# A change to a kernel

A Trainium2 kernel in raw Bass. Each change is traced through the code before it is run; then its result is given, and at the end why.

## The inputs

From the reference program:

~~~python
D_MODEL = 1024
BATCH = 1
SEQ = 1024
DEPTH = 1
N_META = 16
RWKV_HEADS = 8
HEAD_SIZE = 64
RWKV_WIDTH = RWKV_HEADS * HEAD_SIZE
CONV_GROUPS = 8
CONV_WIDTH = D_MODEL // 2
CONV_K = 3
DECAY_LORA = 64
AAA_LORA = 64
GATE_LORA = 128
N_EXPERTS = 32
TOP_K = 4
D_FF = D_MODEL
SWIGLU_ALPHA = 1.702
SWIGLU_LIMIT = 7.0
MOE_BLOCK = 128
NORM_EPS = 1e-5
LNX_EPS = 64e-5
IN_COLS = 3 * RWKV_WIDTH + 3 * CONV_WIDTH + 2 * D_MODEL
kernel_name = "hybrid_rwkv7_shortconv_moe_block"
_drawn_inputs = setup_inputs
def setup_inputs(seed: int = 0) -> dict:
    key = jax.random.key(seed)
    ks = iter(jax.random.split(key, 48))
    f32 = jnp.float32
    R, C, D = RWKV_WIDTH, CONV_WIDTH, D_MODEL
    def nrm(shape, scale):
        return scale * jax.random.normal(next(ks), shape, f32)
    def uni(shape):
        return jax.random.uniform(next(ks), shape, f32, 0.2, 0.8)
    n = jnp.arange(R, dtype=f32) / (R - 1)
    w0_base = (-6.5 + 5.0 * n ** 0.85)[None, :]
    return {
        "x": nrm((BATCH, SEQ, D), 1.0),
        "meta_tokens": nrm((N_META, D), 1.0),
        "ln1_g": 1.0 + nrm((DEPTH, D), 0.01),
        "w_in": nrm((DEPTH, D, IN_COLS), D ** -0.5),
        "mu_r": uni((DEPTH, R)),
        "mu_k": uni((DEPTH, R)),
        "mu_v": uni((DEPTH, R)),
        "mu_w": uni((DEPTH, D)),
        "mu_a": uni((DEPTH, D)),
        "mu_g": uni((DEPTH, D)),
        "w0": w0_base + nrm((DEPTH, R), 0.1),
        "w_w1": nrm((DEPTH, D, DECAY_LORA), D ** -0.5),
        "w_w2": nrm((DEPTH, DECAY_LORA, R), 0.1 * DECAY_LORA ** -0.5),
        "a0": nrm((DEPTH, R), 0.1),
        "w_a1": nrm((DEPTH, D, AAA_LORA), D ** -0.5),
        "w_a2": nrm((DEPTH, AAA_LORA, R), AAA_LORA ** -0.5),
        "w_g1": nrm((DEPTH, D, GATE_LORA), D ** -0.5),
        "w_g2": nrm((DEPTH, GATE_LORA, R), GATE_LORA ** -0.5),
        "k_k": 0.85 + nrm((DEPTH, R), 0.05),
        "k_a": 1.0 + nrm((DEPTH, R), 0.05),
        "r_k": nrm((DEPTH, R), 0.1),
        "lnx_g": 1.0 + nrm((DEPTH, R), 0.01),
        "lnx_b": nrm((DEPTH, R), 0.01),
        "w_o_rwkv": nrm((DEPTH, R, D), R ** -0.5),
        "conv_w": nrm((DEPTH, CONV_K, C), CONV_K ** -0.5),
        "w_o_conv": nrm((DEPTH, C, D), C ** -0.5),
        "w_o": nrm((DEPTH, D, D), D ** -0.5),
        "ln2_g": 1.0 + nrm((DEPTH, D), 0.01),
        "w_router": nrm((DEPTH, D, N_EXPERTS), D ** -0.5),
        "b_router": nrm((DEPTH, N_EXPERTS), 0.01),
        "w_e_gate": nrm((DEPTH, N_EXPERTS, D, D_FF), D ** -0.5),
        "b_e_gate": nrm((DEPTH, N_EXPERTS, D_FF), 0.01),
        "w_e_up": nrm((DEPTH, N_EXPERTS, D, D_FF), D ** -0.5),
        "b_e_up": nrm((DEPTH, N_EXPERTS, D_FF), 0.01),
        "w_e_down": nrm((DEPTH, N_EXPERTS, D_FF, D), D_FF ** -0.5),
        "b_e_down": nrm((DEPTH, N_EXPERTS, D), 0.01),
        "lnf_g": 1.0 + nrm((D,), 0.01),
    }
def setup_inputs(seed=0):
    import zlib
    import numpy as np
    out = dict(_drawn_inputs(seed))
    spreads = {}
    factors = {'mu_w': 8.0,
     'w_w1': 6.143,
     'w_w2': 4.264,
     'lnx_g': 13.944,
     'lnx_b': 13.353,
     'b_e_gate': 23.103,
     'b_e_up': 29.151,
     'b_e_down': 53.166,
     'lnf_g': 154.469,
     'ln2_g': 3.18,
     'b_router': 2.936}
    for name, (base, spread) in spreads.items():
        noise = np.random.default_rng([zlib.crc32(name.encode()), seed]).standard_normal(out[name].shape)
        drawn = base * np.exp(spread * noise) if base else spread * noise
        out[name] = jnp.asarray(drawn.astype(out[name].dtype))
    for name, factor in factors.items():
        out[name] = (out[name] * factor).astype(out[name].dtype)
    return out
~~~

## The kernel

This version passes the check below. Parts that the changes do not touch are left out, as marked.

~~~python
from contextlib import ExitStack
import concourse.bass as bass
from concourse import mybir
class Plan:
    def __init__(self, nc, at):
        self.nc, self.at = nc, at
    def __call__(self, name, shape, dt=mybir.dt.float32):
        size = 4
        for n in shape[1:]:
            size *= n
        t = self.nc.alloc_sbuf_tensor_at(name, shape, dt, offset=self.at)
        self.at += (size + 31) // 32 * 32
        return t[(slice(None),) * len(shape)]
def mixing_program(nc, ctx, a, bank, keep, shared):
    f32 = mybir.dt.float32
    f32r = mybir.dt.float32r
    u32 = mybir.dt.uint32
    ALU = mybir.AluOpType
    ACT = mybir.ActivationFunctionType
    AX = mybir.AxisListType
    D = 1024
    META = 16
    TOK = 1040
    NT = 10
    TP = TOK // NT
    KT = D // 128
    RW = 512
    NJ = RW // 128
    HS = 64
    NCH = 4
    CH = TOK // NCH
    NU = 2 * NT
    NB = NU // 4
    LEVELS = 7
    EPS = 1e-5
    LNX_EPS = 64e-5
    DECAY = 0.6065306597126334
    def sem(name):
        return ctx.enter_context(nc.semaphore(name))
# ... lines 40 to 43 left out
    START = shared['start']
    wk = Plan(nc, START)
    AT = wk("AT", [TP, NU, 4, TP])
# ... lines 47 to 53 left out
    X = wk("X", [TP, NU, 128])
# ... lines 55 to 57 left out
    S = wk("S", [128, NT + 1, HS])
    U = Plan(nc, START + 4 * NU * 4 * TP)("U", [TP, NU, HS])
# ... lines 60 to 126 left out
    bh = com("bh", [128, TOK])
    kh = com("kh", [128, TOK])
    ring_lo = Plan(nc, ring_at)("ring_lo", [128, 3, KT, 128], f32r)
    xm_hi = Plan(nc, J0)("xm_hi", [128, KT, TOK], f32r)
# ... lines 131 to 134 left out
    WO_EARLY = 6
# ... lines 136 to 145 left out
    def wo_raw(q):
        return wo_early[:, q, :] if q < WO_EARLY else wo_late[:, q - WO_EARLY, :]
    def wo_lo(q):
        return wo_early_lo[:, q, :] if q < WO_EARLY else wo_late_lo[:, q - WO_EARLY, :]
    shared.update(mT=mT, wo_hi=wo_hi, wo_raw=wo_raw, wo_lo=wo_lo, m_hi=m_hi, m_lo=m_lo, WO_EARLY=WO_EARLY,
                  after_hi=wk.at + 4 * KT * D, after_wo=wo.at, rt_end=early_at)
    VEC = {}
# ... lines 153 to 158 left out
    JV = {name: i for i, name in enumerate(('mu_r', 'mu_k', 'mu_v', 'w0', 'a0', 'k_k', 'k_a', 'r_k', 'lnx_g', 'lnx_b'))}
    def pj(name):
        return vj[:, JV[name]:JV[name] + 1]
    TA = 'bkav'
    Y_BANK = (0, 1, 7)
    PE_J = ([('z', c) for c in range(NCH)] + [('p', 'r', 0), ('p', 'r', 1)] + [('n', c) for c in range(NCH)]
# ... lines 165 to 167 left out
    STEPS = [(l, b) for l in range(1, LEVELS) for b in range(NB)]
# ... lines 169 to 180 left out
    ACT_J = ([('p', 'k', c) for c in range(NCH)] + [(x, c) for c in range(NCH) for x in 'za'] + ['sq', 'E1', 'E2', 'E0', ('p', 'r', 0), ('p', 'r', 1)]
# ... lines 182 to 186 left out
    DVE_J = (['k_d', 'k', 'kkr'] + [('cs', c) for c in range(NT)]
             + ['csx', 'km', 'kmod', 'nmax', 'nrec', 'kk', 'at', 'ba', 'bh', 'kh', 'pc', 'r_d', 'r', 'rkb', 'rt', 'v_d', 'v']
             + [('A', u) for u in range(NU)] + [('T', 0, b) for b in range(NB)])
    for i in range(len(STEPS) + 1):
# ... lines 191 to 199 left out
    POOL_J = ['vj', 'w2', 'wg2', 'rows', 'cols'] + [(x, b) for b in range(NB) for x in ('M0', 'R0')]
    class Order:
        def __init__(self, sem, labels):
            self.sem, self.labels, self.next = sem, {x: i for i, x in enumerate(labels)}, 0
            assert len(self.labels) == len(labels)
        def done(self, eng, label, j, passed=None):
            eng.wait_ge(self.sem, j * len(self.labels) + self.labels[label] + 1)
            if passed is not None:
                eng.sem_inc(passed, 1)
        def mark(self, ins, label):
            assert self.labels[label] == self.next, label
            self.next = (self.next + 1) % len(self.labels)
            ins.then_inc(self.sem, 1)
    pe_j = Order(sem("pe_j"), PE_J)
    act_j = Order(sem("act_j"), ACT_J)
    dve_j = Order(sem("dve_j"), DVE_J)
# ... lines 216 to 257 left out
    def cols(w, c0, n=128):
        return w[:, bass.ds(c0, n)].rearrange("(k p) c -> p k c", p=128)
    def x_tile(t):
        if t == 0:
            return [((0, META), a['meta_tokens']), ((META, TP), a['x'][0:TP - META, :])]
        return [((0, TP), a['x'][TP * t - META:TP * (t + 1) - META, :])]
# ... lines 264 to 271 left out
        def load(i, c0):
            sp.dma_start(ring[:, i, :, :], cols(w_in, c0)).then_inc(ring_in[i], 16)
# ... lines 274 to 299 left out
        def load_gate(d, into, arrived, i):
            if i < 2:
                sp.dma_start(into[:, i, :, :], cols(w_in, d * 128 + 6 * RW + D * i)).then_inc(arrived[i], 16)
            else:
                sp.dma_start(into[:, 2, 0:4, :], cols(a['w_o_rwkv'], d * 128)).then_inc(arrived[2], 16)
                sp.dma_start(into[:, 2, 4:8, :], cols(a['w_o_conv'], d * 128)).then_inc(arrived[2], 16)
        def load_gates(d, into, arrived):
            for i in range(3):
                load_gate(d, into, arrived, i)
# ... lines 309 to 328 left out
        def step(ins):
            n[0] += 1
            ins.then_inc(pool_c, 1)
            pool.wait_ge(pool_c, n[0])
        def select(out, op, base, pattern, cm, fill):
            step(nc.gpsimd.affine_select(out=out, in_=out, compare_op=op, fill=fill, base=base, pattern=pattern,
                                         channel_multiplier=cm))
# ... lines 336 to 347 left out
        m0 = [[-2, 64], [0, 2]]
        select(m0t, ALU.is_ge, 0, m0, 1, 0.0)
        select(m0t, ALU.is_ge, 0, [[2, 64], [0, 2]], -1, 0.0)
        select(m0t, ALU.is_gt, 0, [[0, 64], [1, 2]], 0, 0.0)
        for l in range(1, LEVELS - 1):
            b = 2 << l
            h = b // 2
            v = mlev[:, l, :]
            pat = [[-b, 128 // b], [0, b]]
            select(v, ALU.is_ge, -h, pat, 1, 0.0)
            select(v, ALU.is_gt, b, [[b, 128 // b], [0, b]], -1, 0.0)
            select(v, ALU.is_gt, h, [[0, 128 // b], [-1, b]], 0, 0.0)
        for c in range(NCH):
            pool.wait_ge(xnT_done, 2 * min(NT, -(-CH * (c + 1) // TP)))
            if c >= 2:
                pool.wait_ge(mix_done, 2 * (c - 1))
            first = 1 if c == 0 else 0
            if first:
                nc.gpsimd.tensor_scalar(dx[:, 0, :, 0:1], xnT[:, :, 0:1], -1.0, None, ALU.mult).then_inc(dx_done, 1)
            nc.gpsimd.tensor_tensor(dx[:, c % 2, :, first:], xnT[:, :, CH * c + first - 1:CH * (c + 1) - 1],
                                    xnT[:, :, CH * c + first:CH * (c + 1)], ALU.subtract).then_inc(dx_done, 1)
        pool.wait_ge(vec_done, 1)
        pool.wait_ge(w2_in, 48)
        with pool.Fori(0, NJ) as j:
            pool.wait_ge(col_free, j + 1)
            pool.sem_inc(pool_passed, 1)
            pool_j.mark(nc.gpsimd.tensor_copy(vj[:, 0:10], vec[:, VEC['mu_r']:VEC['mu_r'] + 40].rearrange(
                "p (a k) -> p a k", k=4)[:, :, bass.ds(j, 1)].rearrange("p a k -> p (a k)")), 'vj')
            pool_j.mark(nc.gpsimd.tensor_copy(w2j[:, :], w2[:, bass.ds(j * 128, 128)]), 'w2')
            pool_j.mark(nc.gpsimd.tensor_copy(wg2j[:, :], wg2[:, bass.ds(j * 128, 128)]), 'wg2')
            for b in range(NB):
                dve_j.done(pool, ('A', 4 * b + 3), j, pool_passed)
                if b == 0:
                    pool_j.mark(nc.gpsimd.memset(Rw[96:128, :, :], 0.0), 'rows')
                    pool_j.mark(nc.gpsimd.memset(Rw[0:96, :, TP:128], 0.0), 'cols')
                    pool_j.done(pool, 'cols', j, pool_passed)
                part = slice(4 * b, 4 * b + 4)
                pool_j.mark(nc.gpsimd.tensor_tensor(Tm[:, part, :], AT[:, part, 0, :], m0t[:, 0:TP].unsqueeze(1).to_broadcast([TP, 4, TP]),
                                                    ALU.mult), ('M0', b))
                pool_j.done(pool, ('M0', b), j, pool_passed)
                pool_j.mark(nc.gpsimd.tensor_tensor(Rm[:, part, :], Tm[:, part, :], ident[0:TP, 0:TP].unsqueeze(1).to_broadcast([TP, 4, TP]),
                                                    ALU.add), ('R0', b))
    def evac_groups():
        return ((0, 4), (4, 8), (8, 10))
    def on_scalar(act):
        for t in range(NT):
            act.wait_ge(x_got[t], 16 * len(x_tile(t)))
            if t:
                act.wait_ge(sq0_done, t)
            nc.scalar.activation(junk[:, :], x_in[:, t, :], ACT.Square, accum_out=ss[:, t:t + 1]).then_inc(sq0_done, 1)
            act.wait_ge(sq0_done, t + 1)
            act.wait_ge(dve_c, 6)
            nc.scalar.activation(rstd[:, t:t + 1], ss[:, t:t + 1], ACT.Sqrt, bias=eps_t[0:TP, :], scale=1.0 / D
                                 ).then_inc(std0_done, 1)
            if t == 1:
                act.wait_ge(vec_ps, 1)
                nc.scalar.activation(vec[:, :], bank[7][:, 0:84], ACT.Copy).then_inc(vec_done, 1)
        for c in range(NCH):
            t = slice(CH * c, CH * (c + 1))
            act.wait_ge(lora_ps, 2 * c + 1)
            nc.scalar.activation(lw[0:64, t], bank[c % 2][0:64, 0:CH], ACT.Tanh).then_inc(lora_done, 1)
            nc.scalar.activation(lw[64:128, t], bank[c % 2][64:128, 0:CH], ACT.Copy).then_inc(lora_done, 1)
            act.wait_ge(lora_ps, 2 * c + 2)
            nc.scalar.activation(lg[:, t], bank[6 + c % 2][:, 0:CH], ACT.Sigmoid).then_inc(lora_done, 1)
        with act.Fori(0, NJ) as j:
            act.wait_ge(col_free, j + 1)
            pool_j.done(act, 'vj', j)
            def project_out(x, c, bk):
                act_j.mark(nc.scalar.activation(pb[:, 'rkv'.index(x), 2 + CH * c:2 + CH * (c + 1)], bank[bk][:, 0:CH], ACT.Copy),
                           ('p', x, c))
            for c in range(NCH):
                act.wait_ge(k_ps, j * NCH + c + 1)
                project_out('k', c, 2 + c)
            for c in range(NCH):
                pe_j.done(act, ('z', c), j)
                act_j.mark(nc.scalar.activation(sg[:, CH * c:CH * (c + 1)], bank[c % 2][:, 0:CH], ACT.Sigmoid,
                                                bias=pj('w0')), ('z', c))
                act_j.mark(nc.scalar.activation(a_t[:, CH * c:CH * (c + 1)], bank[6 + c % 2][:, 0:CH], ACT.Sigmoid,
                                                bias=pj('a0')), ('a', c))
            dve_j.done(act, 'kkr', j)
            act_j.mark(nc.scalar.activation(nrm[:, :], kk[:, :], ACT.Square), 'sq')
            dve_j.done(act, 'csx', j)
            act_j.mark(nc.scalar.activation(e1[:, :], cs[:, :], ACT.Exp, scale=-DECAY), 'E1')
            act_j.mark(nc.scalar.activation(e2[:, :], cs[:, :], ACT.Exp, scale=DECAY), 'E2')
            act_j.mark(nc.scalar.activation(e0[:, :], tmp[:, :], ACT.Exp, scale=-DECAY), 'E0')
            for c in range(NCH):
                if c == 2:
                    pe_j.done(act, ('n', NCH - 1), j)
                    for b in range(NCH):
                        act_j.mark(nc.scalar.activation(nrm[:, CH * b:CH * (b + 1)], bank[4 + b][:, 0:CH], ACT.Sqrt), ('n', b))
                pe_j.done(act, ('p', 'r', c), j)
                project_out('r', c, c % 2)
            for c in range(NCH):
                pe_j.done(act, ('p', 'v', c), j)
                project_out('v', c, c % 2)
            dve_j.done(act, 'v', j)
            q = 0
            for x in TA:
                for g, (g0, g1) in enumerate(evac_groups()):
                    pe_j.done(act, ('t', x, g), j)
                    src = bank[2 + q % 2][0:TP, 0:128 * (g1 - g0)]
                    if x == 'a':
                        dst = X[:, 2 * g0:2 * g1, 0:HS]
                        src = src.rearrange("p (u n) -> p u n", n=HS)
                    else:
                        dst = dict(v=Vt, b=Bt, k=Kt)[x][:, g0:g1, :]
                        src = src.rearrange("p (c n) -> p c n", n=128)
                    act_j.mark(nc.scalar.activation(dst, src, ACT.Copy), ('t', x, g))
                    q += 1
            for g, (g0, g1) in enumerate(((0, 8), (8, 16), (16, 20))):
                pe_j.done(act, ('xa', g), j)
                act_j.mark(nc.scalar.activation(X[:, g0:g1, HS:128], bank[2 + g % 2][0:TP, 0:HS * (g1 - g0)].rearrange(
                    "p (u n) -> p u n", n=HS), ACT.Copy), ('xa', g))
            for b in range(NB):
                pe_j.done(act, ('X', LEVELS - 2, b), j)
                act_j.mark(nc.scalar.activation(Tm[:, 4 * b:4 * b + 4, :], bank[6 + b % 2][0:TP, 0:4 * TP].rearrange(
                    "p (u n) -> p u n", n=TP), ACT.Copy), ('T', LEVELS - 2, b))
            for g, (g0, g1) in enumerate(evac_groups()):
                pe_j.done(act, ('xc', g), j)
                act_j.mark(nc.scalar.activation(x1t[:, g0:g1, :], bank[4 + g % 2][:, 0:TP * (g1 - g0)].rearrange(
                    "p (c n) -> p c n", n=TP), ACT.Copy), ('xc', g))
            for g in range(5):
                pe_j.done(act, ('xb', g), j)
                act_j.mark(nc.scalar.activation(X[:, 4 * g:4 * g + 4, :], bank[6 + g % 2][0:TP, :].rearrange(
                    "p (u n) -> p u n", n=128), ACT.Copy), ('xb', g))
            for g, (g0, g1) in enumerate(evac_groups()):
                pe_j.done(act, ('y', g), j)
                act_j.mark(nc.scalar.activation(y_t[:, TP * g0:TP * g1], bank[Y_BANK[g]][:, 0:TP * (g1 - g0)], ACT.Copy),
                           ('y', g))
            dve_j.done(act, ('yc', NCH - 1), j)
            act_j.mark(nc.scalar.activation(tmp[:, :], y_t[:, :], ACT.Square), 'ysq')
            for c in range(NCH):
                pe_j.done(act, ('var', c), j)
                act_j.mark(nc.scalar.activation(nrm[:, CH * c:CH * (c + 1)], bank[4 + c % 2][:, 0:CH], ACT.Sqrt,
                                                bias=epsx_t[:, :], scale=1.0 / HS), ('var', c))
        def tokens_hi(c):
            nc.scalar.activation(xm_hi[:, :, CH * c:CH * (c + 1)], xnT[:, :, CH * c:CH * (c + 1)], ACT.Copy
                                 ).then_inc(xm_hi_done, 1)
        def weights_hi(i, arrived):
            act.wait_ge(ring_in[i], arrived)
            nc.scalar.activation(ring_hi[:, i, :, :], ring[:, i, :, :], ACT.Copy).then_inc(ring_hi_done, 1)
        def weights2_hi(i, arrived):
            act.wait_ge(ring2_in[i], arrived)
            nc.scalar.activation(ring2_hi[i][:, :, :], ring2[:, i, :, :], ACT.Copy).then_inc(ring2_hi_done, 1)
        act.wait_ge(col_free, NJ + 1)
        tokens_hi(0)
        weights_hi(0, 16 * NJ + 16)
        weights_hi(1, 16 * NJ + 16)
        for c in range(1, NCH):
            tokens_hi(c)
        with act.Fori(0, NJ) as j:
            for i in range(3):
                act.wait_ge(conv_step, j * 6 + 6)
                for c in range(NCH):
                    act.wait_ge(conv_ps, j * 12 + 4 * i + c + 1)
                    nc.scalar.activation(cpb[:, i, 2 + CH * c:2 + CH * (c + 1)], bank[c % 2][:, 0:CH], ACT.Copy
                                         ).then_inc(conv_ev, 1)
                if i == 0:
                    weights_hi(2, j * 16 + 16 * NJ + 16)
                else:
                    weights_hi(i - 1, j * 16 + 16 * NJ + 32)
        def gate_steps(dd, last):
            for s in range(2):
                for c in range(NCH):
                    b = c % 2
                    act.wait_ge(gate_mul, dd * 24 + 12 * s + 3 * c + 3)
                    act.wait_ge(gate_ps, dd * 8 + 4 * s + c + 1)
                    for m in range(2):
                        nc.scalar.activation(gt[:, b, m, :], bank[4 * b + m][:, 0:CH], ACT.Sigmoid).then_inc(gate_sig, 1)
                    if c in (1, 2):
                        if s == 0:
                            weights2_hi(c - 1, dd * 16 + 16)
                        elif not last:
                            weights_hi(c - 1, dd * 16 + 32 * NJ + 32)
        with act.Fori(0, KT // 2 - 1) as dd:
            gate_steps(dd, False)
        gate_steps(KT // 2 - 1, True)
    def on_vector(dve):
        def xnT_copy(t):
            dve.wait_ge(xnT_ps, t + 1)
            for h in range(2):
                nc.vector.tensor_tensor(xnT[:, 4 * h:4 * h + 4, TP * t:TP * (t + 1)],
                                        bank[2 * (t % 2) + h][:, 0:4 * TP].rearrange("p (k t) -> p k t", k=4),
                                        vec[:, VEC['ln1_g'] + 4 * h:VEC['ln1_g'] + 4 * h + 4].unsqueeze(2).to_broadcast(
                                            [128, 4, TP]), ALU.mult).then_inc(xnT_done, 1)
        nc.vector.memset(eps_t[:, :], EPS).then_inc(dve_c, 1)
        nc.vector.memset(zero, 0.0).then_inc(dve_c, 1)
        nc.vector.memset(epsx_t[:, :], LNX_EPS).then_inc(dve_c, 1)
        nc.vector.memset(pc[:, 3:4], 0.0).then_inc(dve_c, 1)
        nc.vector.memset(ones_t[:, :], 1.0).then_inc(dve_c, 1)
        nc.vector.memset(pc[:, 1:2], 0.0).then_inc(col_free, 1)
# ... lines 539 to 564 left out
        def tt(label, out, a_, b_, op):
            dve_j.mark(nc.vector.tensor_tensor(out, a_, b_, op), label)
        def stt(label, out, in0, s, in1, op0, op1):
            dve_j.mark(nc.vector.scalar_tensor_tensor(out=out, in0=in0, scalar=s, in1=in1, op0=op0, op1=op1), label)
        def chunks(x):
            return x.rearrange("p (c t) -> p c t", t=TP)
        with dve.Fori(0, NJ) as j:
            nc.vector.memset(pb[:, :, 0:2], 0.0).then_inc(pbz, 1)
            dve.wait_ge(pbz, j + 1)
            def shift_mix(x, dst):
                i = 'rkv'.index(x)
                act_j.done(dve, ('p', x, NCH - 1), j)
                tt(x + '_d', dst[:, :], pb[:, i, 1:TOK + 1], pb[:, i, 2:TOK + 2], ALU.subtract)
                dve_j.done(dve, x + '_d', j)
                stt(x, dst[:, :], dst[:, :], pj('mu_' + x), pb[:, i, 2:TOK + 2], ALU.mult, ALU.add)
# ... lines 580 to 604 left out
            tt('bh', bh[:, :], tmp[:, :], e2[:, :], ALU.mult)
            tt('kh', kh[:, :], k_t[:, :], e2[:, :], ALU.mult)
            dve_j.mark(nc.vector.tensor_copy(pc[:, :], chunks(e1[:, :])[:, :, TP - 1]), 'pc')
            shift_mix('r', r_t)
# ... lines 609 to 618 left out
            def transpose_blocks(l, b):
                if l == 0:
                    pool_j.done(dve, ('R0', b), j)
                else:
                    dve_j.done(dve, ('R', l, b), j)
                dve_j.mark(nc.vector.transpose(Tw[:, 4 * b:4 * b + 4, :].rearrange("p u n -> p (u n)"),
                                               Rw[:, 4 * b:4 * b + 4, :].rearrange("p u n -> p (u n)")), ('T', l, b))
# ... lines 626 to 662 left out
            dve_j.mark(nc.vector.tensor_copy(S[:, 1, :], np_[:, 0, :]), ('S', 0))
# ... lines 664 to 696 left out
        def tokens_lo(c):
            dve.wait_ge(xm_hi_done, c + 1)
            t = slice(CH * c, CH * (c + 1))
            nc.vector.tensor_tensor(xm_lo[:, :, t], xnT[:, :, t], xm_hi[:, :, t].bitcast(f32), ALU.subtract
                                    ).then_inc(xm_lo_done, 1)
        def weights_lo(i, n):
            dve.wait_ge(ring_hi_done, n)
            nc.vector.tensor_tensor(ring_lo[:, i, :, :], ring[:, i, :, :], ring_hi[:, i, :, :].bitcast(f32), ALU.subtract
                                    ).then_inc(ring_lo_done, 1)
        def weights2_lo(i, n):
            dve.wait_ge(ring2_hi_done, n)
            nc.vector.tensor_tensor(ring2_lo[:, i, :, :], ring2[:, i, :, :], ring2_hi[i][:, :, :].bitcast(f32), ALU.subtract
                                    ).then_inc(ring2_lo_done, 1)
# ... lines 710 to 727 left out
                else:
                    ins = nc.vector.scalar_tensor_tensor(out=c1[:, :], in0=cpb[:, 1, w:w + TOK], scalar=scal, in1=c1[:, :],
                                                         op0=ALU.mult, op1=ALU.add)
                ins.then_inc(conv_step, 1)
                dve.wait_ge(conv_step, j * 6 + 8 + w)
            nc.vector.tensor_tensor(cv[:, bass.ds(j, 1), :].rearrange("p a t -> p (a t)"), cpb[:, 0, 2:], c1[:, :], ALU.mult
                                    ).then_inc(conv_step, 2)
            weights_lo(1, j * 3 + 5)
        nc.vector.memset(dz[:, 2:3], 0.0).then_inc(gate_mul, 6)
        def gate_steps(dd, last):
            for s in range(2):
                for c in range(NCH):
                    b = c % 2
                    dve.wait_ge(gate_sig, dd * 16 + 8 * s + 2 * c + 2)
                    for m in range(2):
                        nc.vector.tensor_tensor(gt[:, b, m, :], gt[:, b, m, :], bank[4 * b + 2 + m][:, 0:CH], ALU.mult
                                                ).then_inc(gate_mul, 1)
                    dve.wait_ge(gate_mul, dd * 24 + 12 * s + 3 * c + 8)
                    nc.vector.tensor_tensor(mT[:, bass.ds(2 * dd + s, 1), CH * c:CH * (c + 1)].rearrange("p a t -> p (a t)"),
                                            gt[:, b, 0, :], gt[:, b, 1, :], ALU.add).then_inc(gate_mul, 1)
                    if c in (1, 2):
                        if s == 0:
                            weights2_lo(c - 1, dd * 2 + c)
                        elif not last:
                            weights_lo(c - 1, dd * 2 + 3 * NJ + 2 + c)
        with dve.Fori(0, KT // 2 - 1) as dd:
            gate_steps(dd, False)
        gate_steps(KT // 2 - 1, True)
    def on_tensor(pe):
        pe.wait_ge(pool_c, 2)
        pe.wait_ge(vec_in, 16)
        nc.tensor.transpose(bank[7][:, 0:84], vrows[:, :], ident[0:84, 0:84]).then_inc(vec_ps, 1)
        for t in range(NT):
            pe.wait_ge(xn_done, t + 1)
            if t >= 2:
                pe.wait_ge(xnT_done, 2 * (t - 1))
            for k in range(KT):
                ins = nc.tensor.transpose(bank[2 * (t % 2) + k // 4][:, (k % 4) * TP:(k % 4 + 1) * TP],
                                          xn[:, t % 2, 128 * k:128 * (k + 1)], ident[0:TP, 0:TP])
            ins.then_inc(xnT_ps, 1)
        pe.wait_ge(xnT_done, 2 * NT)
        def mm(ps, lhsT, rhs, start=True, stop=True):
            return nc.tensor.matmul(ps, lhsT, rhs, start=start, stop=stop)
        def hp(h):
            return slice(HS * h, HS * (h + 1))
        def tp(c):
            return slice(TP * c, TP * (c + 1))
        def project_keys():
            for c in range(NCH):
                for k in range(KT):
                    ins = mm(bank[2 + c][:, 0:CH], ring[:, 1, k, :], xnT[:, k, CH * c:CH * (c + 1)], k == 0, k == KT - 1)
                ins.then_inc(k_ps, 1)
        pe.wait_ge(ring_in[1], 16)
        project_keys()
        pe.wait_ge(lora_in, 48)
        for c in range(NCH):
            b = c % 2
            if c >= 2:
                pe.wait_ge(lora_done, 3 * (c - 1))
            pe.wait_ge(mix_done, 2 * c + 1)
            for k in range(KT):
                mm(bank[b][0:64, 0:CH], lraw[:, k, 0:64], xmix[:, b, 0, k, :], k == 0, k == KT - 1)
                ins = mm(bank[b][64:128, 0:CH], lraw[:, k, 64:128], xmix[:, b, 1, k, :], k == 0, k == KT - 1)
            ins.then_inc(lora_ps, 1)
            pe.wait_ge(mix_done, 2 * c + 2)
            for k in range(KT):
                ins = mm(bank[6 + b][:, 0:CH], lraw[:, k, 128:256], xmix[:, b, 2, k, :], k == 0, k == KT - 1)
            ins.then_inc(lora_ps, 1)
        pe.wait_ge(lora_done, 3 * NCH)
        with pe.Fori(0, NJ) as j:
            pool_j.done(pe, 'wg2', j)
            pe.wait_ge(col_free, j + 1)
            for c in range(NCH):
                if c >= 2:
                    act_j.done(pe, ('a', c - 2), j)
                mm(bank[c % 2][:, 0:CH], w2j[0:64, :], lw[0:64, CH * c:CH * (c + 1)])
                pe_j.mark(mm(bank[6 + c % 2][:, 0:CH], w2j[64:128, :], lw[64:128, CH * c:CH * (c + 1)]), ('z', c))
            for q in range(2 * NCH):
                x, c = 'rv'[q // NCH], q % NCH
                if c == 0:
                    pe.wait_ge(ring_in['rkv'.index(x)], j * 16 + 16)
                if q < 2:
                    act_j.done(pe, ('z', 2 + c), j)
                else:
                    act_j.done(pe, ('p', 'rv'[(q - 2) // NCH], (q - 2) % NCH), j)
                for k in range(KT):
                    ins = mm(bank[c % 2][:, 0:CH], ring[:, 'rkv'.index(x), k, :], xnT[:, k, CH * c:CH * (c + 1)], k == 0, k == KT - 1)
                pe_j.mark(ins, ('p', x, c))
                if q == 1:
                    act_j.done(pe, 'sq', j)
                    for b in range(NCH):
                        pe_j.mark(mm(bank[4 + b][:, 0:CH], bones[:, :], nrm[:, CH * b:CH * (b + 1)]), ('n', b))
            dve_j.done(pe, 'bh', j)
            q = 0
            for x in TA:
                if x == 'v':
                    dve_j.done(pe, 'v', j)
                for g, (g0, g1) in enumerate(evac_groups()):
                    if q >= 2:
                        act_j.done(pe, ('t', TA[(q - 2) // 3], (q - 2) % 3), j)
                    for c in range(g0, g1):
                        src = dict(v=v_t, b=bh, k=kh)[x][:, tp(c)] if x != 'a' else ar[:, c, 0, :]
                        ins = nc.tensor.transpose(bank[2 + q % 2][0:TP, 128 * (c - g0):128 * (c - g0 + 1)], src, ident[:, :])
                    pe_j.mark(ins, ('t', x, g))
                    q += 1
            for u in range(NU):
                c, h = u // 2, u % 2
                if u >= 4:
                    dve_j.done(pe, ('A', u - 4), j)
                b = bank[4 + u % 4]
                mm(b[0:TP, 0:2 * TP], bh[hp(h), tp(c)], ar[hp(h), c, :, :].rearrange("p m t -> p (m t)"))
                pe_j.mark(mm(b[0:TP, 2 * TP:4 * TP], kh[hp(h), tp(c)], ar[hp(h), c, :, :].rearrange("p m t -> p (m t)")),
                          ('A', u))
            dve_j.done(pe, ('A', NU - 1), j)
            act_j.done(pe, ('t', 'v', 2), j)
            for g, (g0, g1) in enumerate(((0, 8), (8, 16), (16, 20))):
                if g == 2:
                    act_j.done(pe, ('xa', 0), j)
                for u in range(g0, g1):
                    ins = mm(bank[2 + g % 2][0:TP, HS * (u - g0):HS * (u - g0 + 1)], AT[:, u, 2, :], Vt[:, u // 2, hp(u % 2)])
                pe_j.mark(ins, ('xa', g))
            def transpose_r(l, b):
                if b >= 2:
                    act_j.done(pe, ('T', l, b - 2), j)
                for m in range(4):
                    ins = nc.tensor.transpose(bank[6 + b % 2][0:TP, TP * m:TP * (m + 1)], Rm[:, 4 * b + m, :], ident[0:TP, 0:TP])
                pe_j.mark(ins, ('X', l, b))
            act_j.done(pe, ('xa', 2), j)
            for i in range(len(STEPS) + 2):
                if i < len(STEPS):
                    l, b = STEPS[i]
                    if l == LEVELS - 1:
                        act_j.done(pe, ('T', l - 1, b), j)
                    else:
                        dve_j.done(pe, ('T', l - 1, b), j)
                    if i >= 2:
                        dve_j.done(pe, ('P',) + STEPS[i - 2], j, pe_passed if l == LEVELS - 1 else None)
                    for m in range(4):
                        u = 4 * b + m
                        if l == LEVELS - 1:
                            ins = mm(bank[2 + i % 2][HS:TP, HS * m:HS * (m + 1)], AT[0:HS, u, 0, HS:TP], Tm[0:HS, u, 0:HS])
                        else:
                            ins = mm(bank[2 + i % 2][0:TP, TP * m:TP * (m + 1)], AT[:, u, 0, :], Tm[:, u, :])
                    pe_j.mark(ins, ('P', l, b))
                if 1 <= i <= len(STEPS):
                    l, b = STEPS[i - 1]
                    dve_j.done(pe, ('P', l, b), j, pe_passed if l == LEVELS - 1 else None)
                    for m in range(4):
                        u = 4 * b + m
                        if l == LEVELS - 1:
                            n = TP - HS
                            ins = mm(bank[4 + (i - 1) % 2][0:HS, n * m:n * (m + 1)], P1[HS:TP, (i - 1) % 2, m, 0:HS], Rm[HS:TP, u, HS:TP])
                        else:
                            ins = mm(bank[4 + (i - 1) % 2][0:TP, TP * m:TP * (m + 1)], P1[:, (i - 1) % 2, m, :], Rm[:, u, :])
                    pe_j.mark(ins, ('D', l, b))
                if i >= 2 and STEPS[i - 2][0] == LEVELS - 2:
                    l, b = STEPS[i - 2]
                    dve_j.done(pe, ('R', l, b), j)
                    transpose_r(l, b)
            dve_j.done(pe, ('R', LEVELS - 1, NB - 1), j)
            for g, (g0, g1) in enumerate(evac_groups()):
                if g == 2:
                    act_j.done(pe, ('xc', 0), j)
                for c in range(g0, g1):
                    for h in range(2):
                        ins = mm(bank[4 + g % 2][hp(h), TP * (c - g0):TP * (c - g0 + 1)], X[:, 2 * c + h, 0:HS],
                                 Rm[:, 2 * c + h, :])
                pe_j.mark(ins, ('xc', g))
            for g in range(5):
                if g >= 2:
                    act_j.done(pe, ('xb', g - 2), j)
                for m in range(4):
                    u = 4 * g + m
                    ins = mm(bank[6 + g % 2][0:TP, 128 * m:128 * (m + 1)], Rm[:, u, :], X[:, u, :])
                pe_j.mark(ins, ('xb', g))
            act_j.done(pe, ('xb', 4), j)
            for g in range(2):
                for c in range(5 * g, 5 * g + 5):
                    for h in range(2):
                        ins = mm(bank[2 + g][hp(h), HS * (c % 5):HS * (c % 5 + 1)], X[:, 2 * c + h, 0:HS], Bt[:, c, hp(h)])
                pe_j.mark(ins, ('m', g))
            for g in range(2):
                for c in range(5 * g, 5 * g + 5):
                    for h in range(2):
                        o = bank[4 + g][hp(h), HS * (c % 5):HS * (c % 5 + 1)]
                        mm(o, Bt[:, c, hp(h)], X[:, 2 * c + h, HS:128], True, False)
                        ins = mm(o, Kt[:, c, hp(h)], Vt[:, c, hp(h)], False, True)
                pe_j.mark(ins, ('nn', g))
            def y_at(c, h):
                g = min(c // 4, 2)
                return bank[Y_BANK[g]][hp(h), TP * (c - 4 * g):TP * (c - 4 * g + 1)]
            for c in range(NT):
# ... lines 920 to 961 left out
        def three(ps, w_hi, w_lo, t, start, stop):
            mm(ps, w_hi, xm_hi[:, t[0], t[1]], start, False)
            mm(ps, w_hi, xm_lo[:, t[0], t[1]], False, False)
            return mm(ps, w_lo, xm_hi[:, t[0], t[1]], False, stop)
# ... lines 966 to 1007 left out
def experts_program(nc, ctx, a, bank, shared, out):
# ... lines 1009 to 1011 left out
    ALU = mybir.AluOpType
    ACT = mybir.ActivationFunctionType
    AX = mybir.AxisListType
    D = 1024
    META = 16
    TOK = 1040
    NT = 10
    TP = TOK // NT
    KT = D // 128
    E = 32
    TOPK = 4
    LIMIT = 7.0
    ALPHA = 1.702
    EPS = 1e-5
    ROWS = 128
    OV = 32
    WIDE = ROWS + OV
    MAXR = shared['rounds']
    SLOTS = shared['slots']
    MAXQ = 96
    assert MAXR < MAXQ
    HK, HC = 4, 512
    NPIECE = 12
    NRING = 4
    NRAW = 6
    LEAD = 3
# ... lines 1038 to 1041 left out
    def sem(name):
        return ctx.enter_context(nc.semaphore(name))
    gate_ps, up_ps, y_ps, ov_ps, tx_ps, ta_ps = bank[0], bank[1], bank[2:4], bank[4:6], bank[6], bank[7]
    mT, wo_hi, wo_raw, wo_lo, m_hi, m_lo = (shared[x] for x in ('mT', 'wo_hi', 'wo_raw', 'wo_lo', 'm_hi', 'm_lo'))
    WO_EARLY = shared['WO_EARLY']
# ... lines 1047 to 1052 left out
    FT = (TOK - META) // 128
# ... lines 1054 to 1057 left out
    LAST_COUNTS = (TOK - 1) // ROWS
# ... lines 1059 to 1082 left out
    before = rt("before", [TP, NT + 1, E])
# ... lines 1084 to 1117 left out
    def raw_piece(j):
        s = j % NRAW
        return raw_first[:, s, :, :] if s < 4 else raw_rest[:, s - 4, :, :]
# ... lines 1121 to 1154 left out
    WO_SPLITS = {}
# ... lines 1156 to 1188 left out
    def sems(name, n):
        return [sem(f"{name}{i}") for i in range(n)]
# ... lines 1191 to 1225 left out
    X_WIDE = (7, 8, 9, 10)
    def x_bank(f, wide):
        return ov_ps[0] if f == 1 and not wide else tx_ps
    def piece_of(j):
        if j < 8:
            return (w_gate, w_up)[j // 2 % 2], j % 2, j // 4
        return w_down, (j - 8) // 2, j % 2
    def on_sync(sp):
# ... lines 1234 to 1252 left out
        def load(e_reg, n, j, wide):
            if wide:
                sp.wait_ge(ov_used, n + 1 - NRAW)
            else:
                sp.wait_ge(lo_done, n + 1 - NRAW + NRING)
            sp.sem_inc(sp_passed, 1)
            load_now(e_reg, j)
        def load_now(e_reg, j):
            w, kh, ch = piece_of(j)
            sp.dma_start(raw_piece(j).rearrange("p k c -> p (k c)"),
                         w[bass.ds(e_reg, 1), kh, ch, :, :].rearrange("a p c -> (a p) c")).then_inc(raw_in[j % NRAW], 16)
        e0 = sp.value_load(table[0:1, 0:1], min_val=0, max_val=E - 1)
        sp.wait_ge(lo_done, NRING)
# ... lines 1266 to 1337 left out
        def make_pads():
            nc.gpsimd.memset(xo_rows, 0.0).then_inc(pads_done, 1)
            nc.gpsimd.memset(bias_t.bitcast(f32), 0.0).then_inc(pads_done, 1)
            nc.gpsimd.iota(part_ov, pattern=[[4, 2]], base=0, channel_multiplier=0).then_inc(pads_done, 1)
            pool.wait_ge(pads_done, 3)
            for c in range(1, 4):
                nc.gpsimd.iota(part_ov[OV * c:OV * (c + 1), :], pattern=[[4, 2]], base=c, channel_multiplier=0).then_inc(pads_done, 1)
            pool.wait_ge(pads_done, 6)
            pool.dma_start(h_d[TOK:TOK + 64, :], xo_rows[OV:OV + 64, :]).then_inc(y_out[0], 16)
            for n in range(2):
                pool.dma_start(h_d[TOK + 64 + OV * n:TOK + 64 + OV * (n + 1), :], xo_rows[96:128, :]).then_inc(y_out[1], 16)
# ... lines 1349 to 1366 left out
        def get_biases(r):
            e = pool.value_load(table[0:1, bass.ds(r, 1)], min_val=0, max_val=E - 1)
            pool.dma_start(bias_t[0:6, :], bias_d[bass.ds(e, 1), :, :].rearrange("a n c -> (a n) c")).then_inc(bias_got, 16)
# ... lines 1370 to 1433 left out
        def gate_exp(u):
            act.wait_ge(gexp_in, u + 1)
            nc.scalar.activation(gates[:, u, :], gates[:, u, :], ACT.Exp).then_inc(gexp_done, 1)
        def split_m_hi(t):
            if t >= 2:
                act.wait_ge(wo_ps, 2 * (t - 1))
            nc.scalar.activation(m_hi[:, t % 2, :, :], mT[:, :, TP * t:TP * (t + 1)], ACT.Copy).then_inc(wo_m_hi_done, 1)
        def split_wo_hi(q):
            if q == 0:
                act.wait_ge(wo_in[0], 16)
            if q == WO_EARLY:
                act.wait_ge(wo_in[1], 16)
            if q == KT:
                act.wait_ge(wo_in[2], 16)
            nc.scalar.activation(wo_hi[:, q // KT, q % KT, :], wo_raw(q), ACT.Copy).then_inc(wo_m_hi_done, 1)
# ... lines 1449 to 1487 left out
        def split_hi(n, use, j):
            act.wait_ge(raw_in[j % NRAW], use)
            act.wait_ge(piece_used, n + 1)
            nc.scalar.activation(w_hi[:, j % NRING, :, :], raw_piece(j), ACT.Copy).then_inc(hi_done, 1)
        def x_hi_part(r, f, wide):
            act.wait_ge(xT_ps[f], r + 1)
            tx = x_bank(f, wide)[:, :].rearrange("p (k s) -> p k s", k=4)
            if f < 2:
                nc.scalar.activation(x_hi[:, 4 * f:4 * f + 4, :], tx, ACT.Copy).then_inc(xhi_done[f], 1)
            else:
                nc.scalar.activation(x_ov[:, 4 * (f - 2):4 * (f - 2) + 4, :], tx[:, :, 0:OV], ACT.Copy).then_inc(xov_done[f - 2], 1)
        def a_hi_part(r, h):
            act.wait_ge(aT_ps[0], r * 2 + h + 2)
            nc.scalar.activation(a_hi[:, 4 * h:4 * h + 4, :], ta_ps[:, :].rearrange("p (k s) -> p k s", k=4),
                                 ACT.Copy).then_inc(ahi_done, 1)
        def a_ov_part(r, h):
            act.wait_ge(aT_ps[1], r * 2 + h + 2)
            nc.scalar.activation(a_ov[:, 4 * h:4 * h + 4, :], ta_ps[:, 0:128].rearrange("p (c s) -> p c s", c=4),
                                 ACT.Copy).then_inc(aov_done, 1)
# ... lines 1507 to 1573 left out
        def link(ins):
            steps[0] += 1
            ins.then_inc(route, 1)
            dve.wait_ge(route, steps[0])
# ... lines 1578 to 1611 left out
        def split_m_lo(t):
            dve.wait_ge(wo_m_hi_done, WO_SPLITS['m', t])
            nc.vector.tensor_tensor(m_lo[:, t % 2, :, :], mT[:, :, TP * t:TP * (t + 1)], m_hi[:, t % 2, :, :].bitcast(f32),
                                    ALU.subtract).then_inc(wo_m_lo_done, 1)
        def split_wo_lo(q):
            dve.wait_ge(wo_m_hi_done, WO_SPLITS['w', q])
            nc.vector.tensor_tensor(wo_lo(q), wo_raw(q), wo_hi[:, q // KT, q % KT, :].bitcast(f32), ALU.subtract
                                    ).then_inc(wo_m_lo_done, 1)
# ... lines 1620 to 1693 left out
        def split_lo(n, j):
            dve.wait_ge(hi_done, n + 1)
            nc.vector.tensor_tensor(w_lo[:, j % NRING, :, :], raw_piece(j),
                                    w_hi[:, j % NRING, :, :].bitcast(f32), ALU.subtract).then_inc(lo_done, 1)
        def x_lo_part(r, f, wide):
            dve.wait_ge(xhi_done[f], r + 1)
            part = (slice(None), slice(4 * f, 4 * f + 4), slice(None))
            nc.vector.tensor_tensor(x_lo[part], x_bank(f, wide)[:, :].rearrange("p (k s) -> p k s", k=4), x_hi[part].bitcast(f32),
                                    ALU.subtract).then_inc(xlo_done[f], 1)
        def a_lo_part(r, h):
            dve.wait_ge(ahi_done, r * 2 + h + 1)
            part = (slice(None), slice(4 * h, 4 * h + 4), slice(None))
            nc.vector.tensor_tensor(a_lo[part], ta_ps[:, :].rearrange("p (k s) -> p k s", k=4), a_hi[part].bitcast(f32),
                                    ALU.subtract).then_inc(alo_done, 1)
# ... lines 1708 to 1755 left out
        def finish(t):
            dve.wait_ge(fstd_done, t + 1)
            nc.vector.reciprocal(frs[:, t:t + 1], frs[:, t:t + 1]).then_inc(frs_done, 1)
            dve.wait_ge(frs_done, t + 1)
            nc.vector.scalar_tensor_tensor(out=h_fin[:, t, :], in0=h_fin[:, t, :], scalar=frs[:, t:t + 1], in1=gf_b,
                                           op0=ALU.mult, op1=ALU.mult).then_inc(fin_done, 1)
# ... lines 1762 to 1764 left out
        def project_out(t, n):
            if n == 0:
                pe.wait_ge(wo_m_lo_done, WO_SPLITS['m', t])
            if t >= 2:
                pe.wait_ge(wo_add, 2 * (t - 2) + n + 1)
            ps = bank[2 * (t % 2) + n][0:TP, :]
            for k in range(KT):
                if t == 0:
                    pe.wait_ge(wo_m_lo_done, WO_SPLITS['w', KT * n + k])
                nc.tensor.matmul(ps, m_hi[:, t % 2, k, :], wo_hi[:, n, k, :], start=k == 0, stop=False)
                nc.tensor.matmul(ps, m_hi[:, t % 2, k, :], wo_lo(KT * n + k), start=False, stop=False)
                ins = nc.tensor.matmul(ps, m_lo[:, t % 2, k, :], wo_hi[:, n, k, :], start=False, stop=k == KT - 1)
            ins.then_inc(wo_ps, 1)
        pe.wait_ge(gate_mul, 3 * KT * 4 + 6)
        def rank_tile(u):
            pe.wait_ge(chosen_done, u + 1)
            if u == 0:
                pe.wait_ge(pool_const, 2)
                pe.wait_ge(dve_const, 1)
            if u >= 2:
                pe.wait_ge(rank_read, u - 1)
            ps = bank[6 + u % 2][0:TP, E:2 * E]
            nc.tensor.matmul(ps, tri, chosen[:, u, :], start=True, stop=False)
            nc.tensor.matmul(ps, ones[:, 0:TP], before[:, u, :], start=False, stop=True).then_inc(rank_ps, 1)
# ... lines 1789 to 1824 left out
        def x_part(r, f, wide):
            pe.wait_ge(rows_in[f // 2], r * 16 + 16)
            if wide and f in (1, 2):
                pe.wait_ge(xlo_done[f - 1], r + 1)
            if f == 3:
                pe.wait_ge(xov_done[0], r + 1)
            for k in range(4):
                c = (4 * (f % 2) + k) * 128
                ins = nc.tensor.transpose(x_bank(f, wide)[:, k * 128:(k + 1) * 128], (x_rows, xo_rows)[f // 2][:, c:c + 128], ident[:, :])
            ins.then_inc(xT_ps[f], 1)
        def a_part(r, h, wide):
            pe.wait_ge(glu_done[0], r * 2 + h + 2)
            pe.wait_ge(alo_done, r * 2 + h + 1)
            if wide:
                pe.wait_ge(aov_done, r * 2 + h + 1)
            for k in range(4):
                ins = nc.tensor.transpose(ta_ps[:, k * 128:(k + 1) * 128], u_t[:, k * 128:(k + 1) * 128], ident[:, :])
            ins.then_inc(aT_ps[0], 1)
        def a_ov_part(r, h):
            pe.wait_ge(glu_done[1], r * 2 + h + 2)
            pe.wait_ge(alo_done, r * 2 + h + 2)
            nc.tensor.transpose(ta_ps[:, 0:128], u_ov, ident[:, :]).then_inc(aT_ps[1], 1)
        def products(ps, m_hi, m_lo, slot, k0, start, stop):
            for k in range(HK):
                hi, lo = m_hi[:, k0 + k, :], m_lo[:, k0 + k, :]
                nc.tensor.matmul(ps[:, :], hi, w_hi[:, slot, k, :], start=start and k == 0, stop=False)
                nc.tensor.matmul(ps[:, :], hi, w_lo[:, slot, k, :], start=False, stop=False)
                ins = nc.tensor.matmul(ps[:, :], lo, w_hi[:, slot, k, :], start=False, stop=stop and k == HK - 1)
            return ins
        def ov_products(ps, m, j, k0, start, stop):
            for k in range(HK):
                for c in range(4):
                    ins = nc.tensor.matmul(ps[OV * c:OV * (c + 1), 0:128], m[:, k0 + k, :], raw_piece(j)[:, k, 128 * c:128 * (c + 1)],
                                           start=start and k == 0, stop=stop and k == HK - 1)
            return ins
        def ov_bias(ps, kind, c0, start, stop):
            for c in range(4):
                ins = nc.tensor.matmul(ps[OV * c:OV * (c + 1), 0:128], kind_ov[:, kind, :],
                                       bias_t[:, c0 + 128 * c:c0 + 128 * (c + 1)].bitcast(f32), start=start, stop=stop)
            return ins
# ... lines 1865 to 1936 left out
def program(nc, a, out):
    f32 = mybir.dt.float32
    u32 = mybir.dt.uint32
    TOK, D, E, TOPK, ROWS = 1040, 1024, 32, 4, 128
    TP, NT = 104, 10
    MAXR = (TOK * TOPK + E * (ROWS - 1)) // ROWS + 2
    with ExitStack() as ctx:
        bank = [ctx.enter_context(nc.psum_tensor(f"bank{i}", [128, 512], f32)) for i in range(8)]
        hn_d = nc.dram_tensor("hn_d", (TOK + ROWS, D), f32).ap()
        h_d = nc.dram_tensor("h_d", (TOK + ROWS, D), f32).ap()
        slots = (TOK + ROWS - 1) // ROWS * ROWS
        slot_d = nc.dram_tensor("slot_d", ((E + 1) * slots, 2), u32).ap()
        bias_d = nc.dram_tensor("bias_d", (E, 6, D), f32).ap()
# ... lines 1950 to 1955 left out
        shared['zero_out'] = ctx.enter_context(nc.semaphore("zero_out"))
        for name in ("wo_add", "gate_mul"):
            shared[name] = ctx.enter_context(nc.semaphore(name))
        shared["h_in"] = [ctx.enter_context(nc.semaphore(f"h_in{n}")) for n in range(NT // 2)]
        shared["wo_in"] = [ctx.enter_context(nc.semaphore(f"wo_in{n}")) for n in range(3)]
        empty_rows = [hn_d[TOK:TOK + ROWS, :]]
        shared.update(hn_d=hn_d, h_d=h_d, slot_d=slot_d, slots=slots, bias_d=bias_d, rounds=MAXR, empty_rows=empty_rows,
                      zeroed=16 * len(empty_rows))
# ... lines 1964 to 1968 left out
        def _(sp):
            for part in (mixing, experts):
                part[0](sp)
        @block.gpsimd
        def _(pool):
            for part in (mixing, experts):
                part[1](pool)
        @block.scalar
        def _(act):
            for part in (mixing, experts):
                part[2](act)
        @block.vector
        def _(dve):
            for part in (mixing, experts):
                part[3](dve)
        @block.tensor
        def _(pe):
            for part in (mixing, experts):
                part[4](pe)
_INS = ['x', 'meta_tokens', 'ln1_g', 'w_in', 'mu_r', 'mu_k', 'mu_v', 'mu_w', 'mu_a', 'mu_g', 'w0', 'w_w1', 'w_w2', 'a0', 'w_a1', 'w_a2',
        'w_g1', 'w_g2', 'k_k', 'k_a', 'r_k', 'lnx_g', 'lnx_b', 'w_o_rwkv', 'conv_w', 'w_o_conv', 'w_o', 'ln2_g', 'w_router', 'b_router',
        'w_e_gate', 'b_e_gate', 'w_e_up', 'b_e_up', 'w_e_down', 'b_e_down', 'lnf_g']
_VECTORS = ['mu_w', 'mu_a', 'mu_g', 'ln1_g', 'mu_r', 'mu_k', 'mu_v', 'w0', 'a0', 'k_k', 'k_a', 'r_k', 'lnx_g', 'lnx_b', 'conv_w']
def kernel(**inputs):
# ... lines 1993 to 2000 left out
    for name, x in laid_out.items():
# ... lines 2002 to 2005 left out
        ap = nc.dram_tensor(f"in_{name}", x.shape, _mybir.dt.from_np(x.dtype), kind="ExternalInput").ap()
        a[name] = ap if name in ('meta_tokens', 'lnf_g') else ap[0]
    out = nc.dram_tensor("out_0", (1024, 1024), _mybir.dt.float32, kind="ExternalOutput").ap()
# ... lines 2009 to 2012 left out
~~~

## The check

Each version is built for the chip and then run in the instruction-level simulator with its race detector on. The run must end, and the outputs must be finite and agree with the reference within bounds. A version can fail by a data race, a semaphore race, a deadlock, NaN or inf, wrong values, a read of memory that it has not written, or a refusal by the build. The simulator fills memory that was never written with NaN and refuses most reads of bytes that still belong to an earlier tile.

## Change 1, to the kernel above

~~~diff
--- before.py
+++ after.py
@@ -440,7 +440,6 @@
             for c in range(NCH):
                 pe_j.done(act, ('p', 'v', c), j)
                 project_out('v', c, c % 2)
-            dve_j.done(act, 'v', j)
             q = 0
             for x in TA:
                 for g, (g0, g1) in enumerate(evac_groups()):
~~~

### Trace

1. The diff has one hunk, in the ACT program's `act.Fori(0, NJ)` body. It removes `dve_j.done(act, 'v', j)`, which stood between the four `project_out('v', ...)` calls and the `for x in TA` evacuation loop. That wait was on semaphore dve_j for `j * len + labels['v'] + 1`. The statements below it write Bt, Kt, X and Vt from banks 2 and 3. No shape, index, increment or buffer changes.

2. Do the counts still work? The call had no `passed` argument, so no `sem_inc` disappears with it. act_j still marks the same labels in the same order, and dve_j is still incremented by DVE alone. Removing a wait cannot make another wait unreachable, so no hang arises here.

3. What did the wait order for ACT itself? Each ('t', x, g) copy first runs `pe_j.done(act, ('t', x, g), j)`, so its PSUM source is complete. Banks 2 and 3 alternate with q. PE at q >= 2 waits `act_j.done(pe, ('t', TA[(q - 2) // 3], (q - 2) % 3), j)`, so a bank is refilled only after its evacuation. The bank traffic stays ordered.

4. Could the destinations Bt, Kt or X overlay something that DVE still reads up to 'v'? Their placement lies mostly in lines left out (47 to 53, 55 to 57, 60 to 126). This cannot be decided from the print and is not used.

5. What did the wait order for others, through act_j? PE enters the transposes with `dve_j.done(pe, 'bh', j)`. TA is 'bkav'. The sources are `dict(v=v_t, b=bh, k=kh)[x][:, tp(c)]`, or `ar[:, c, 0, :]` for 'a'. DVE_J has 'bh', then 'kh', 'pc', 'r_d', 'r', 'rkb', 'rt', 'v_d', 'v'. The wait on 'bh' therefore covers bh and everything before it, but not kh, which is one increment later.

6. By hand for j = 0. q = 0 and q = 1 transpose bh for g = 0, 1 with no further wait, and q = 2 waits ACT's ('t','b',0). At q = 3, x = 'k', g = 0: PE waits ACT's ('t','b',1), then reads kh columns 0 to 415 (c = 0 to 3). In the old code ACT reached ('t','b',0) only after dve_j had counted 'v', and so 'kh'. PE inherited that order at q = 2 and q = 3. In the new code ACT reaches ('t','b',0) on pe_j alone, and PE's own last DVE count is 'bh'.

7. Is there another route by which 'kh' precedes PE's read? PE's earlier waits in the body are pool_j 'wg2', col_free, ACT's 'a', 'z', 'sq' and 'p' labels, and ring_in. ACT's earlier DVE waits are 'kkr' and 'csx', both before 'bh' in DVE_J. `shift_mix('r', r_t)` makes DVE wait for ACT, which is the wrong direction. The explicit `dve_j.done(pe, 'v', j)` sits under `if x == 'v'`, at q = 9, after all three kh transposes. No printed line closes it.

8. The write is `tt('kh', kh[:, :], k_t[:, :], e2[:, :], ALU.mult)`, a DVE write over 1040 columns, against PE reads of the same columns at q = 3, 4, 5. The Trainium skill's overview page says that engines run in parallel and synchronize only through semaphores. The 'bh' increment fires at the end of bh and says nothing of the instruction after it. Even if kh usually lands while PE transposes bh, nothing orders the two. A middle trip (j = 2) and the last (j = 3) have the same relation, with counts shifted by j * len.

9. Remaining places. For x = 'a', ar[:, c, 0, :] appears to come from 'at', before 'bh' in DVE_J; its writing line is left out, so only the label supports this. For x = 'v', PE's own 'v' wait covers v_t. The A products read both halves of ar, and kh, after that same wait, so 'rt' is counted by then. `dve_j.done(pe, ('A', NU - 1), j)` also covers later readers. The fault is thus confined to the kh transposes, apart from the unseen overlays of step 4.

10. Weighing: the lost transitive edge DVE 'kh' to ACT ('t','b',1) to PE ('t','k',0) leaves a write and a read of kh in SBUF unordered on the very first j. A race detector should report it there. Were PE to run ahead at j = 0, it could also meet unwritten bytes, but the missing order is present on every schedule. The forecast is a data race on kh between DVE and PE.

Verdict before the run: it fails with a data race (chance of passing: 6 in 100).

### Result

The version failed with a data race.

~~~text
RaceCondition: Single-core race (core 0)
READ(kh_120) without proper synchronization with prior op WRITE(kh_120) which is DVE instruction #167, but this READ is only synchronized with DVE instructions through #166.
Prior Instruction I-2834 : DVE TensorTensor out=[dt.float32@kh_120_set:[[1040, 128], [1, 1040]]] in=[dt.float32@k_t_70_set:[[1040, 128], [1, 1040]], dt.float32@e2_75_set:[[1040, 128], [1, 1040]]] op=AluOpType.mult  update:S[dve_j]++1
Current Instruction I-4988 :  PE Matmult wait:S[act_j]>=R[PE_tmp_4985] out=[dt.float32@bank3_set:[[512, 104], [1, 128]]] in=[dt.float32@ident_49_set:[[128, 128], [1, 128]], dt.float32@kh_120_set:[[1040, 128], [1, 104]]] start_tensor_calc=True stop_tensor_calc=True is_transpose=True tile_size=(128, 128) tile_position=(0, 0) 
~~~

## Trying a fix

Steps 6 to 8 found this fault. I-2834 is the 'kh' multiply, DVE instruction #167; I-4988 is the q = 3 transpose into bank3, ordered only through #166. PE needs a 'kh' count of its own, which its entry wait can supply.

~~~diff
--- before.py
+++ after.py
@@ -817,5 +817,5 @@
                     for b in range(NCH):
                         pe_j.mark(mm(bank[4 + b][:, 0:CH], bones[:, :], nrm[:, CH * b:CH * (b + 1)]), ('n', b))
-            dve_j.done(pe, 'bh', j)
+            dve_j.done(pe, 'kh', j)
             q = 0
             for x in TA:
~~~

Label 'kh' follows 'bh', so one wait covers both sources before q = 0, and ACT inherits it through pe_j. DVE reaches 'kh' before it waits for the r and v projections, which PE has already issued, so no cycle arises. The remaining risk is Bt, Kt or X overlaying something used between 'pc' and 'v', such as e1, r_t or pb. Their placement is left out, so a second race may show. Chance of passing: 66 in 100.

The patched version passed the check.

The run confirms that the patch cures the race; the patched version was not run on a chip. ACT stays free of the 'v' wait, and the overlay risk that the forecast guessed from left-out lines did not show in this run. The patch orders more than needed: the bh transposes at q = 0 to 2 now wait for the kh multiply too, which gives up that overlap.

## Why change 1 failed

The deciding rule is in the Trainium skill's overview page: engines run in parallel and are ordered only through semaphores. Before the change, `dve_j.done(act, 'v', j)` protected the kh reads. 'v' lies after 'kh' in DVE_J, and PE inherited that order through its act_j waits at q >= 2.

A chip is exposed too, because PE may read stale or unwritten kh. Neither version was run on a chip, so how often PE would lose the race there is not shown.

The trace in hindsight. Steps 5 to 8 decided it, and they hold. Step 4 left the overlays of Bt, Kt and X open, and step 9's label-only argument for ar rested on left-out lines. The patched version, which also lacks the ACT wait, passed, so the check found no fault there in the simulator.

To carry over. When a semaphore wait is removed from one engine, list the other engines that relied on it through that engine's later increments, and check that each of their reads and writes is still ordered, by a wait or a chain of waits, after the instruction on which it depends. A count that stops one instruction short does not order it.
